# A change to a kernel

A Trainium2 kernel in Tile. Each change is traced through the code before it is run; then its result is given, and at the end why.

## The inputs

From the reference program:

~~~python
D_MODEL = 1024
BATCH = 1
SEQ = 1024
DEPTH = 2
GRID_W = 64
CTX_LEN = 256
HEAD = 64
D_RWKV = D_MODEL // 2
H_RWKV = D_RWKV // HEAD
D_CONV = D_MODEL // 4
D_FOUR = D_MODEL - D_RWKV - D_CONV
FOUR_GROUP = 64
G_FOUR = D_FOUR // FOUR_GROUP
LORA_W = 64
LORA_A = 64
LORA_G = 128
D_RWKV_IN = 3 * D_RWKV + 2 * LORA_W + 2 * LORA_A + LORA_G
RWKV_SPLITS = (D_RWKV, 2 * D_RWKV, 3 * D_RWKV, 3 * D_RWKV + LORA_W, 3 * D_RWKV + 2 * LORA_W,
               3 * D_RWKV + 2 * LORA_W + LORA_A, 3 * D_RWKV + 2 * LORA_W + 2 * LORA_A)
D_IN = D_RWKV_IN + 3 * D_CONV + D_FOUR
CONV_W = 3
N_GROUPS = 4
EXPERTS_PER_GROUP = 8
N_EXPERTS = N_GROUPS * EXPERTS_PER_GROUP
TOP_K = 2
D_EXPERT = D_MODEL // 2
MOE_BLOCK = 128
RMS_EPS = 1e-6
GN_EPS = 64e-5
kernel_name = "hybrid_rwkv7_shortconv_fourier_hmoe_dit"
_drawn_inputs = setup_inputs
def setup_inputs(seed: int = 0) -> dict:
    key = jax.random.key(seed)
    k = jax.random.split(key, 32)
    f32 = jnp.float32
    L, D = DEPTH, D_MODEL
    def nrm(i, shape, s):
        return jax.random.normal(k[i], shape, f32) * s
    return {
        "x": nrm(0, (BATCH, SEQ, D), 1.0),
        "c": nrm(1, (BATCH, D), 1.0),
        "ctx": nrm(2, (BATCH, CTX_LEN, D), 1.0),
        "c_ctx": nrm(3, (D,), 1.0),
        "ada_w": nrm(4, (L, D, 6 * D), 0.5 * D ** -0.5),
        "ada_b": nrm(5, (L, 6 * D), 0.02),
        "norm1_g": 1.0 + nrm(6, (L, D), 0.05),
        "norm2_g": 1.0 + nrm(7, (L, D), 0.05),
        "w_in": nrm(8, (L, D, D_IN), D ** -0.5),
        "mu_shift": jax.random.uniform(k[9], (L, D_RWKV_IN), f32),
        "decay_w0": jax.random.uniform(k[10], (L, 2, D_RWKV), f32, -6.0, -1.0),
        "decay_w2": nrm(11, (L, 2, LORA_W, D_RWKV), 0.5 * LORA_W ** -0.5),
        "iclr_a0": nrm(12, (L, 2, D_RWKV), 0.1),
        "iclr_a2": nrm(13, (L, 2, LORA_A, D_RWKV), 0.5 * LORA_A ** -0.5),
        "gate_g2": nrm(14, (L, LORA_G, D_RWKV), LORA_G ** -0.5),
        "k_k": 0.85 + nrm(15, (L, D_RWKV), 0.05),
        "k_a": 1.0 + nrm(16, (L, D_RWKV), 0.05),
        "r_k": nrm(17, (L, H_RWKV, HEAD), 0.1),
        "gn_w": 1.0 + nrm(18, (L, D_RWKV), 0.05),
        "gn_b": nrm(19, (L, D_RWKV), 0.02),
        "conv_w": nrm(20, (L, CONV_W, D_CONV), 0.5),
        "conv_gain": 1.0 + nrm(21, (L, D_CONV), 0.05),
        "four_gain": 1.0 + nrm(22, (L, D_FOUR), 0.05),
        "w_out": nrm(23, (L, D, D), D ** -0.5),
        "router_g_w": nrm(24, (L, D, N_GROUPS), D ** -0.5),
        "router_g_b": nrm(25, (L, N_GROUPS), 0.01),
        "router_e_w": nrm(26, (L, D, N_EXPERTS), D ** -0.5),
        "router_e_b": nrm(27, (L, N_EXPERTS), 0.01),
        "exp_gate": nrm(28, (L, N_EXPERTS, D, D_EXPERT), D ** -0.5),
        "exp_up": nrm(29, (L, N_EXPERTS, D, D_EXPERT), D ** -0.5),
        "exp_down": nrm(30, (L, N_EXPERTS, D_EXPERT, D), D_EXPERT ** -0.5),
        "final_g": 1.0 + nrm(31, (D,), 0.05),
    }
def setup_inputs(seed=0):
    import zlib
    import numpy as np
    out = dict(_drawn_inputs(seed))
    spreads = {}
    factors = {'decay_w2': 4.782,
     'iclr_a0': 5.141,
     'k_a': 2.698,
     'gn_w': 4.719,
     'gn_b': 7.865,
     'conv_gain': 3.537,
     'four_gain': 3.595,
     'router_g_b': 20.278,
     'router_e_b': 21.201,
     'norm2_g': 2.686}
    for name, (base, spread) in spreads.items():
        noise = np.random.default_rng([zlib.crc32(name.encode()), seed]).standard_normal(out[name].shape)
        drawn = base * np.exp(spread * noise) if base else spread * noise
        out[name] = __import__('jax').numpy.asarray(drawn.astype(out[name].dtype))
    for name, factor in factors.items():
        out[name] = (out[name] * factor).astype(out[name].dtype)
    return out
~~~

## The kernel

This version passes the check below. Parts that the changes do not touch are left out, as marked.

~~~python
import math
import numpy as np
from contextlib import contextmanager, nullcontext
import concourse.bass as bass
import concourse.tile as tile
import concourse.bacc as bacc
from concourse import mybir
F32 = mybir.dt.float32
F32R = mybir.dt.float32r
I32 = mybir.dt.int32
U32 = mybir.dt.uint32
AF = mybir.ActivationFunctionType
OP = mybir.AluOpType
AX = mybir.AxisListType
PSUM = bass.MemoryType.PSUM
DRAM = bass.MemoryType.DRAM
P = 128
D = 1024
L = 1024
LC = 256
T = L + LC
NT = T // P
KD = D // P
# ... lines 24 to 28 left out
C = 64
NCH = T // C
CC = math.exp(-0.5)
EPS = 1e-6
GN_EPS = 64e-5
# ... lines 34 to 40 stand in the diff
W_SCAN = (3, 3, 4)
NL, NH, NW, N2, NS = 14, 16, 9, 2, 14
HT, HC = T // 2, NCH // 2
# ... lines 44 to 49 left out
NV = _o
class Pace:
# ... lines 52 to 57 stand in the diff
            self.left = 0.0
            self.one(nullcontext())
    def start(self, stream):
        self.stream = stream
        self.cost = next(stream)
    def point(self, mm, weight):
        self.points.append((mm.ins, weight))
# ... lines 65 to 71 stand in the diff
            self.cost = self.stream.send(ctx)
        except StopIteration:
# ... lines 74 to 80 stand in the diff
        total = sum(w for _, w in points)
        for ins, w in points:
            self.left += w * n / total
            first = True
            while self.cost is not None and self.left > self.cost / 2:
                self.left -= self.cost
                self.one(self.tc.issue_after(ins) if first else nullcontext())
                first = False
    def free(self, n=1e9, until=None):
        while self.cost is not None and n > 0 and not (until and until()):
            n -= self.cost
            self.one(nullcontext())
class K:
    def __init__(self, tc, a):
        self.tc, self.nc, self.a = tc, tc.nc, a
    def vec(self, n, i=0, w=None):
        o, ww = VOFF[n]
        return self.vt[:, o + i:o + i + (w or 1)]
# ... lines 99 to 104 left out
    def wk(self, shape, dt):
        return self.sb.tile(shape, dt, name="wk", bufs=NW)
    def st(self, shape, dt):
        self.nst = (self.nst + 1) % NS
        return self.sc.tile(shape, dt, name=f"st{self.nst}", bufs=1)
# ... lines 110 to 116 stand in the diff
        first = traced[-1]
        yield
        assert self.nc.cur_bb is cur
# ... lines 120 to 126 stand in the diff
                                                                            mybir.DependencyReason.DATA), reason="in_order")
            before[i.engine] = i.name
# ... lines 129 to 132 left out
    def consts(self, pool):
        nc, a = self.nc, self.a
        self.ident = pool.tile([P, P], F32, name="ident")
# ... lines 136 to 147 left out
        self.wc = [pool.tile([P, 4, NCH], F32, name=f"wc{d}") for d in range(2)]
# ... lines 149 to 164 left out
    def ada(self, cols, wt, bt, ps, dst=None):
        nc, a = self.nc, self.a
        st = {}
# ... lines 168 to 179 left out
        def work(k, ws):
            if k == 0:
                st["ps"] = ps()
            for q, p in enumerate(part):
                nc.tensor.matmul(st["ps"][p, :], self.cc[:, k, :], ws[q // 2][:, q % 2 * 512:q % 2 * 512 + 512],
                                 start=(k == 0), stop=(k == KD - 1))
            if k < KD - 1:
                return
            b = st["b"]
            for q, (p, (l, cs)) in enumerate(zip(part, half)):
                nc.vector.tensor_tensor(b[p, :], st["ps"][p, :], b[p, :], op=OP.add)
                if dst is None:
                    nc.sync.dma_start(self.mod[l][:, cs], b[p, :])
                    continue
                pt = ps()
                for j in range(4):
                    nc.tensor.matmul(pt[:, 2 * j:2 * j + 2], b[p, j * P:(j + 1) * P], self.ident[p, p], start=True,
                                     stop=True)
                nc.vector.tensor_copy(dst[:, 4 * q:4 * q + 4].rearrange("p q s -> p (q s)"), pt[:, :8])
# ... lines 199 to 205 left out
        nc.scalar.activation(sd, ss, AF.Sqrt, bias=self.eps[:, 0:1], scale=1.0 / n)
# ... lines 207 to 209 left out
    def begin(self, l):
        tc, nc = self.tc, self.nc
        self.hp = tc.alloc_tile_pool(name="hp", bufs=1, reuse_waits="tile")
        self.hh = self.hp.tile([P, KD, T], F32R, name="hh")
        self.hl_ = self.hp.tile([P, KD, T], F32R, name="hl")
        self.n1 = tc.alloc_tile_pool(name="n1", bufs=2, reuse_waits="tile")
        self.n1p = tc.alloc_tile_pool(name="n1p", bufs=2, space=PSUM, reuse_waits="tile")
        self.am = self.n1.tile([P, 8, 2], F32, name="am", bufs=1)
        self.vt = self.vts[l]
        self.pre = {}
    def begun(self):
# ... lines 221 to 229 stand in the diff
        return wh, wl
    def scales(self):
# ... lines 232 to 235 left out
    def norm1(self, t0, xs):
        nc = self.nc
        n, w = len(xs), 1 if t0 < 2 else 0
        for k in range(KD):
# ... lines 240 to 242 left out
            hf = self.n1.tile([P, 512], F32, name="hf", bufs=3)
            if k % 2:
                nc.scalar.activation(hf[:, :n * P], ps[:, :n * P], AF.Identity, bias=self.mc[:, k, w:w + 1],
                                     scale=self.am[:, k, w:w + 1])
# ... lines 247 to 251 left out
    def start(self, x):
        nc, tc = self.nc, self.tc
        self.begin(0)
        wp = tc.alloc_tile_pool(name="ad", bufs=2, side="right", reuse_waits="tile")
        pp = tc.alloc_tile_pool(name="adp", bufs=1, space=PSUM, reuse_waits="tile")
        w_a = lambda: wp.tile([P, 1024], F32, name="w", bufs=10)
        p_a = lambda: pp.tile([P, 512], F32, name="ps", bufs=2)
        b_a = lambda: wp.tile([P, 512], F32, name="b", bufs=2)
        mc = self.ada([(0, 0), (0, D)], w_a, b_a, p_a, self.mc)
        xs = []
# ... lines 262 to 273 left out
        for t0, n in ((0, 2), (2, 4), (6, 4)):
# ... lines 275 to 278 left out
    def inproj(self, l, last):
# ... lines 280 to 283 left out
        sp = tc.alloc_tile_pool(name="ip", bufs=1, reuse_waits="tile")
        un = tc.alloc_tile_pool(name="un", bufs=1, side="right", reuse_waits="tile")
        pp = tc.alloc_tile_pool(name="ipp", bufs=1, space=PSUM, reuse_waits="tile")
        qp = tc.alloc_tile_pool(name="ipq", bufs=1, space=PSUM, reuse_waits="tile")
        up = tc.alloc_tile_pool(name="unp", bufs=1, space=PSUM, side="right", reuse_waits="tile")
        pace = Pace(tc)
        om = sp.tile([P, 15], F32, name="om")
        nc.vector.tensor_scalar(om, self.vec("mu", 0, 15), -1.0, 1.0, op0=OP.mult, op1=OP.add)
        hka = sp.tile([P, 4], F32, name="hka")
        nc.vector.tensor_scalar(hka, self.vec("ka", 0, 4), 0.5, None, op0=OP.mult)
        oka = sp.tile([P, 4], F32, name="oka")
# ... lines 295 to 307 left out
        zs = sp.tile([P, T], F32, name="zs")
        nc.gpsimd.memset(zs, 0.0)
        bk_ = [up, 2]
# ... lines 311 to 317 stand in the diff
                    for i, (w, h) in enumerate(((wh, hh), (wh, hl), (wl, hh))):
                        with (yield n / 512):
                            if ps is None:
                                ps = pp.tile([P, 512], F32, name="pb", bufs=2)
                                pace.open = True
                            mm = nc.tensor.matmul(ps[:, :n], w[:, k, :], h[:, k, c0:c0 + n], start=(k == 0 and i == 0),
                                                  stop=(k == KD - 1 and i == 2))
# ... lines 325 to 331 stand in the diff
            return un.tile([P, D], F32, name=tags[-1], bufs=2 if tags[-1] == "X" else 1)
        adas, loaded = [], []
        for c0 in (2 * D, 4 * D):
            adas += self.ada([(l, c0), (l, c0 + D)], w_a, lambda: un.tile([P, 512], F32, name="kd", bufs=2),
                             lambda: qp.tile([P, 512], F32, name="pq"))
        def between():
            while adas and len(loaded) < 3:
                loads, work = adas.pop(0)
                loaded.append((work, loads()))
            if loaded:
                work, ws = loaded.pop(0)
                work(ws)
        def evac(new):
            dst = []
            def use(ps, sl):
                if not dst:
                    dst.append(new())
                nc.scalar.activation(dst[0][:, sl], ps, AF.Copy)
# ... lines 350 to 356 stand in the diff
            zl = z[:, LC:].rearrange("p (r c) -> p r c", c=64)
            sl = zs[:, LC:].rearrange("p (r c) -> p r c", c=64)
            nc.sync.dma_start(sl[0:P:4, :, 1:], zl[0:P:4, :, :-1])
            nc.sync.dma_start(sl[1:P:4, :, :-1], zl[1:P:4, :, 1:])
            nc.sync.dma_start(zs[2:P:4, LC + 64:], z[2:P:4, LC:T - 64])
            nc.sync.dma_start(zs[3:P:4, LC:T - 64], z[3:P:4, LC + 64:])
            if ctx:
# ... lines 364 to 374 stand in the diff
            def late():
                ps = qp.tile([P, 512], F32, name="pl")
                for t in range(NT):
                    with pace.after() if t == 0 else nullcontext():
                        nc.tensor.matmul(ps[:, 2 * t:2 * t + 2], sq[:, t * P:(t + 1) * P], self.hsel2, start=True,
                                         stop=True)
                inv = sp.tile([P, NT, 2], F32, name="inv", bufs=2)
                invf = inv.rearrange("q t e -> q (t e)")
                nc.scalar.activation(invf, ps[:, :2 * NT], AF.Sqrt)
                nc.vector.tensor_scalar(invf, invf, 1e-12, None, op0=OP.max)
                nc.vector.reciprocal(invf, invf)
                invs.append(inv)
            pace.defer(Q_LATE, late)
        def heads(p, hf, k, inv):
            kk = un.tile([P, HT], F32, name="kk")
            ps = bank()
            for t in range(5):
                for e in range(2):
                    nc.tensor.matmul(ps[64 * e:64 * e + 64, t * P:(t + 1) * P],
                                     inv[:, 5 * hf + t, e:e + 1].to_broadcast([P, 64]), self.ident, start=True, stop=True)
            nc.vector.scalar_tensor_tensor(kk, k[:, hf * HT:(hf + 1) * HT], self.vec("kk", p), ps[:, :HT],
                                           op0=OP.mult, op1=OP.mult)
            return kk.rearrange("q (c t) -> q c t", t=C)
        cv = lambda t, hf: t[:, hf * HT:(hf + 1) * HT].rearrange("q (c t) -> q c t", t=C)
        flat = lambda v: v.rearrange("q c t -> q (c t)")
        def gates(p, hf, d, lw, la):
            t0 = hf * HT
            hs = slice(64 * d, 64 * d + 64)
            sg = un.tile([P, HC, C], F32, name="sg")
            aa = un.tile([P, HC, C], F32, name="aa")
            for i, (w, src, dst) in enumerate(((w2, lw, sg), (a2, la, aa))):
                ps = bank().rearrange("q (h t) -> q h t", h=2)[:, :, :320]
                for q in range(2):
                    mm = nc.tensor.matmul(ps[:, q], w[hs, p * P:(p + 1) * P],
                                          src[hs, t0 + 320 * q:t0 + 320 * (q + 1)], start=True, stop=True)
                pace.point(mm, W_GATE[i])
                nc.scalar.activation(flat(dst).rearrange("q (h t) -> q h t", h=2), ps, AF.Tanh,
# ... lines 412 to 440 stand in the diff
            else:
# ... lines 442 to 447 stand in the diff
                nc.sync.dma_start(self.prD[p][:, hf * HT:(hf + 1) * HT], flat(kds[0]))
            return ar, bk
        def attn(p, hf, d, ar, bk):
# ... lines 451 to 453 left out
            img = slice(hf * HC, (hf + 1) * HC)
            Xs = [un.tile([P, 2, HC, C], F32, name="X", bufs=2) for _ in range(2)]
            for c0, n in ((0, 4), (4, 3), (7, 3)):
# ... lines 457 to 462 left out
                pace.point(mm, W_ATTN)
                for e in range(2):
# ... lines 465 to 484 stand in the diff
                    for e in range(2):
                        h = half(e)
                        mm = nc.tensor.matmul(ps[:, e, c], left(e, c0 + c), self.ident[h, h], start=True, stop=True)
                pace.point(mm, W_ATTN)
                bt = un.tile([P, 5, P], F32, name="bt", bufs=2)
                nc.scalar.activation(bt[:, :n].rearrange("q c (e d) -> q c e d", e=2),
# ... lines 491 to 496 stand in the diff
                gt, tmp = (un.tile([P, w], F32, name=name)[:n] for w, name in ((1024, "gt"), (256, "tmp")))
            else:
                gt = new()[:n]
                gt, tmp = gt[:, :1024], gt[:, 1024:1280]
            img = self.blocks(j0, n)
            nc.sync.dma_start(gt, img)
            gt = gt.rearrange("q (i a) -> q i a", a=32)
            nc.gpsimd.memset(gt.rearrange("q s t -> q (s t)")[:, 0:1024:33], 1.0)
            for j in range(30, 0, -1):
                w = 31 - j
                tv = tmp[:, :j * w].rearrange("q (i a) -> q i a", a=w)
                eng.tensor_tensor(tv, gt[:, 0:j, j:j + 1].to_broadcast([n, j, w]),
                                  gt[:, j:j + 1, j + 1:32].to_broadcast([n, j, w]), op=OP.mult)
                eng.tensor_tensor(gt[:, 0:j, j + 1:32], gt[:, 0:j, j + 1:32], tv, op=OP.add)
            def finish():
                nc.sync.dma_start(img, gt.rearrange("q i a -> q (i a)"))
            return finish
        def merge(u, new, bank="pq"):
            p, hf, d = places[u]
# ... lines 516 to 520 left out
            for e, (r, o) in enumerate(ro):
                m = 2 * u + e
                nc.vector.memset(AM[o, :, lo], 0.0)
# ... lines 524 to 530 stand in the diff
                        with ctx:
                            nc.tensor.matmul(pq[r, c, :], AM[r, c, lo], self.ident[r, r], start=True, stop=True)
# ... lines 533 to 538 stand in the diff
                        for r, o in ro:
                            with ctx:
                                if st == 0:
# ... lines 542 to 544 left out
                            ctx = nullcontext()
                    pace.point(mm, W_MERGE)
                    for e, (r, o) in enumerate(ro):
                        if st == 0:
# ... lines 549 to 561 stand in the diff
                    for t in range(n):
                        with pace.after() if t == 0 else nullcontext():
                            nc.tensor.transpose(ps[:, t].rearrange("q e d -> q (e d)"),
                                                zo[:, (t0 + t) * P:(t0 + t + 1) * P], self.ident)
                    vt = un.tile([P, 4, 2, C], F32, name="bt", bufs=2)
                    nc.scalar.activation(vt[:, :n], ps[:, :n], AF.Copy)
# ... lines 568 to 574 stand in the diff
            z = dst[0]
            yield from project(19 + i, times(z), not last)
# ... lines 577 to 619 left out
        def fourier(i):
            f = sp.tile([P, T], F32, name="lw")
# ... lines 622 to 647 left out
                nc.tensor.matmul(ps[0:1, s * P:(s + 1) * P], pe[:, 640 + s:641 + s], cs_[0][:, 0:P], start=True, stop=True)
            xe = cs_[0][0:1, 256 * (i + 1):256 * (i + 2)].rearrange("q (s c) -> q s c", s=2)
# ... lines 650 to 669 stand in the diff
                yield from spill(i)
            yield from gate()
            ys = []
            for i in range(2):
                ys.append((yield from conv(i)))
            if bk_[1] > 1:
                yield pace.HOLD
            yield from conv_norm(ys)
            cs_.append(sp.tile([P, T], F32, name="zs"))
            nc.sync.dma_start(cs_[0][:, :256], a["dft_ch"])
            for i in range(2):
                yield from fourier(i)
        lw = []
        self.pace = pace
        units = [(p, hf, d) for p in range(2) for hf in range(2) for d in range(2)]
        units += [(p, 0, d) for p in (2, 3) for d in range(2)]
# ... lines 686 to 726 stand in the diff
        def beside():
            last_inv = inverse(14, 2, nc.gpsimd, lambda: sp.tile([P, T], F32, name="v"))
            for fin, u, n in ((inverting, 12, Q_AT[0]), (last_inv, 14, Q_AT[1])):
# ... lines 730 to 733 left out
                ms = [merge(u, lambda: sp.tile([P, T], F32, name="zs")), merge(u + 1, by_l, "pl")]
# ... lines 735 to 741 stand in the diff
            while pace.cost is not None:
                pace.feed(Q_SCAN)
# ... lines 744 to 747 left out
    def fourier2(self, last, sp, pp):
        nc, a = self.nc, self.a
        ns, nt = (1, 4) if last else (2, 5)
        xcs, st = [], {}
        def first():
# ... lines 753 to 757 left out
            st["xe"] = xe = sp.tile([1, 2, 256], F32, name="xe", bufs=1)
# ... lines 759 to 763 left out
        def finish(ps_u, v, m, n=2):
# ... lines 765 to 783 left out
            ps = pp.tile([P, 2, 256], F32, name="pl")
# ... lines 785 to 807 left out
            ps = pp.tile([P, 2, 256], F32, name="pl")
# ... lines 809 to 863 left out
        sp, pp = self.sc, self.scp
# ... lines 865 to 868 left out
        seq = [list(range(10)), [1, 0] + list(range(9, 1, -1))]
# ... lines 870 to 963 left out
    def whole(g):
        while True:
            try:
                next(g)
            except StopIteration as e:
                return e.value
    def reader(self, l):
        nc, a = self.nc, self.a
        sp, pp = self.sp, self.scp
# ... lines 973 to 1044 left out
        sp, pp = self.sp, self.pp
# ... lines 1046 to 1126 left out
        p_a = lambda: pp.tile([P, 512], F32, name="pl")
# ... lines 1128 to 1143 left out
    NOV = 18
    def router(self, last, R):
        nc, a = self.nc, self.a
        sp, pp = self.sp, self.pp
        V = nc.vector
        NOV = self.NOV
# ... lines 1150 to 1225 left out
                V.tensor_copy(R["gate"][:, t, 0:1], den[:, i])
                V.tensor_tensor(R["gate"][:, t, 1:2], den[:, i], ed[:, i], op=OP.mult)
# ... lines 1228 to 1243 left out
        def primary():
            rows(R["gat"][:, 0:NE], R["sca"][:, 0:NE], ids, 32)
        def finish():
# ... lines 1247 to 1249 left out
            ct = pp.tile([P, 32], F32, name="pl")
# ... lines 1251 to 1279 left out
            for c in range(2):
# ... lines 1281 to 1294 left out
                for i0 in range(0, m, 2):
# ... lines 1296 to 1304 left out
                    pid = pp.tile([P, NOV], F32, name="pl")
                    for i, (ro, bo) in enumerate(rb_):
                        nc.tensor.matmul(pid, ro, bo[:, :NOV], start=i == 0, stop=i == 1)
                    V.tensor_tensor(val, val, pid, op=OP.add)
# ... lines 1309 to 1315 stand in the diff
        for xg in xgs:
            nc.gpsimd.memset(xg, 0.0)
# ... lines 1318 to 1339 left out
        def turn(x, k4):
            if k4 == 0:
                x.xT = [self.wk([P, KD, P], F32R) for _ in range(2)]
            pt = pp.tile([P, 4, P], F32, name=("pl", "pm")[k4])
            for k in range(4):
                kk = k4 * 4 + k
                nc.tensor.transpose(pt[:, k, :], x.xg[:, kk * P:(kk + 1) * P], self.ident)
            self.split(x.xT[0][:, k4 * 4:k4 * 4 + 4], x.xT[1][:, k4 * 4:k4 * 4 + 4], pt)
        PASS = ((0, 0), (0, 1), (1, 0))
        def up(x, h):
# ... lines 1350 to 1353 left out
            for k in range(2):
                kk = 2 * h + k
# ... lines 1356 to 1360 left out
            x.s = self.sb.tile([P, 512], F32, name="s2", bufs=N2)
            nc.scalar.activation(x.s, x.g, AF.Sigmoid)
            nc.vector.tensor_tensor(x.s, x.s, x.g, op=OP.mult)
            nc.vector.tensor_tensor(x.s, x.s, x.u, op=OP.mult)
# ... lines 1365 to 1373 stand in the diff
            for f in range(4):
                dw = x.cut.pop(8 + f)
# ... lines 1376 to 1391 left out
        xs = {}
        def ask():
            e, i = next(asked, (None, None))
            if e is not None:
# ... lines 1396 to 1401 stand in the diff
                ask()
            x = xs[0]
            for h in range(3):
                cut(x, 2 * h, 2 * h + 1)
# ... lines 1406 to 1415 stand in the diff
                if e:
                    out(xs.pop(e - 1))
# ... lines 1418 to 1455 left out
        xts = [self.residual(xmid, t) for t in range(t0, t0 + 4)]
# ... lines 1457 to 1478 left out
    def residual(self, xmid, t):
        xt = self.wk([P, D], F32)
        self.nc.sync.dma_start(xt, xmid[t * P:(t + 1) * P, :])
        return xt
# ... lines 1483 to 1488 stand in the diff
        def row(src):
            r = self.xg()
# ... lines 1491 to 1493 left out
        xs, t0 = [], 2 if last else 0
        for t in range(2 if last else 0, NT):
# ... lines 1496 to 1502 left out
            xt = xts.pop(0) if xts else self.residual(xmid, t)
            y0 = sp.tile([P, D], F32, name="y0", bufs=5)
# ... lines 1505 to 1513 stand in the diff
            r = sp.tile([P, 1], F32, name="r")
            nc.scalar.activation(r, ss, AF.Sqrt, bias=self.eps[:, 0:1], scale=1.0 / D)
# ... lines 1516 to 1521 left out
            nc.vector.tensor_scalar(y0, xt, r, None, op0=OP.mult)
            xs.append(y0)
# ... lines 1524 to 1529 stand in the diff
    return (np.cos(ang) * scale), (np.sin(ang) * scale)
def host(inputs):
    f = lambda v: np.ascontiguousarray(np.asarray(v), dtype=np.float32)
    I = {k: np.asarray(v) for k, v in inputs.items()}
# ... lines 1534 to 1566 left out
    I = {k: np.asarray(v) for k, v in inputs.items()}
# ... lines 1568 to 1581 left out
    I = {k: np.asarray(v) for k, v in inputs.items()}
# ... lines 1583 to 1595 left out
def trace(tc, a, out):
# ... lines 1597 to 1602 left out
    k.rlD = [[dram(f"rlD{d}{e}", [NCH, P, 4, 2 * C]) for e in range(2)] for d in range(2)]
    k.abD = [dram(f"abD{d}", [NCH // 2, P, 2, 4, 2 * C]) for d in range(2)]
    k.btD = [dram(f"btD{d}", [NCH, P, 4, P]) for d in range(2)]
    k.prD, k.vT = dram("prD", [4, P, T]), dram("vT", [4, P, T])
    k.vE = [dram(f"vE{e}", [T, 256]) for e in range(2)]
    k.fD = dram("fD", [2, P, T])
    k.lgT = dram("lgT", [P, T])
# ... lines 1610 to 1615 left out
    xs = [a["x0"], dram("x1", [T, D])]
    xmid, hx = dram("xmid", [T, D]), dram("hx", [T, D])
    yb = dram("yb", [2 * T, D])
    cp = tc.alloc_tile_pool(name="const", bufs=1)
# ... lines 1620 to 1622 left out
        vts.append(cp.tile([P, NV], F32, name=f"vt{l}"))
# ... lines 1624 to 1626 left out
    R = {"gate": cp.tile([P, NT, 2], F32, name="gate"), "gat": cp.tile([P, nb], I32, name="gat"),
         "sca": cp.tile([P, nb], I32, name="sca"), "nov": cp.tile([1, 1], I32, name="nov"),
         "ovx": cp.tile([1, k.NOV], I32, name="ovx")}
    k.start(xs[0])
    for l in range(DEPTH):
        last = l == DEPTH - 1
        beside = k.inproj(l, last)
        k.sc = tc.alloc_tile_pool(name="sc", bufs=2, side="right", reuse_waits="tile")
        k.scp = tc.alloc_tile_pool(name="scp", bufs=1, space=PSUM, side="right", reuse_waits="tile")
        fill = None
        for step, _ in enumerate(k.scan(l, last)):
            if fill is None:
                if next(beside, True) is None:
                    continue
                k.sp = tc.alloc_tile_pool(name="w", bufs=2, reuse_waits="tile")
                k.lp = tc.alloc_tile_pool(name="ldp", bufs=1, reuse_waits="tile")
                k.pp = tc.alloc_tile_pool(name="wp", bufs=1, space=PSUM, reuse_waits="tile")
# ... lines 1644 to 1665 left out
        k.sc.release()
        k.sb = tc.alloc_tile_pool(name="v", bufs=2, side="right", reuse_waits="tile")
# ... lines 1668 to 1677 stand in the diff
        k.sp.release()
        if last:
            k.n1 = tc.alloc_tile_pool(name="n1", bufs=2, reuse_waits="tile")
# ... lines 1681 to 1703 left out
~~~

## The check

Each version is built for the chip and then run in the instruction-level simulator with its race detector on. The run must end, and the outputs must be finite and agree with the reference within bounds. A version can fail by a data race, a semaphore race, a deadlock, NaN or inf, wrong values, a read of memory that it has not written, or a refusal by the build. The simulator fills memory that was never written with NaN and refuses most reads of bytes that still belong to an earlier tile. Tile gives a tile its slot at its first write; tiles of one tag take their slots in the order in which the code first writes them, while other ready work may be reordered; a deadlock over slots is found when the kernel is built.

## Change 1, to the kernel above

~~~diff
--- before.py
+++ after.py
@@ -34,7 +34,8 @@
 NCK = [(0, 256), (256, 512), (768, 512)]
 SEG = [(0, LC), (LC, L)]
 W_GATE, W_ATTN, W_MERGE = (4, 16), 4, 3
-Q_FIRST, Q_UNIT, Q_TAIL, Q_SCAN, Q_LATE, Q_AT = (40, 35), ((52, 35), (49, 24)), ((40, 60, 40), (20, 60, 40)), 10, 40, (1, 8)
+Q_FIRST, Q_UNIT, Q_TAIL, Q_SCAN, Q_LATE, Q_AT = (20, 0), ((52, 35), (49, 24)), ((40, 60, 40), (20, 60, 40)), 10, 30, (1, 8)
+Q_MIX = 24
 E_AT, F_AT = (32, 3), (2, 3)
 Q_NORM = 4, 4, 0
 T_AT, R_AT = ((3, 3, 4), (2, 2, 3), (2, 1, 2)), ((7, 10), (4, 7))
@@ -52,6 +53,7 @@
     def __init__(self, tc):
         self.tc, self.points, self.left, self.later, self.last = tc, [], 0.0, [], None
         self.open = False
+        self.pinned = True
     HOLD = 1e9
     def go(self):
         if self.cost == self.HOLD:
@@ -65,7 +67,7 @@
     def defer(self, n, fn):
         self.later.append([n, fn])
     def after(self):
-        return self.tc.issue_after(self.last)
+        return nullcontext() if self.pinned else self.tc.issue_after(self.last)
     def one(self, ctx):
         cost = self.cost
         try:
@@ -74,7 +76,7 @@
             self.cost = None
         for x in self.later:
             x[0] -= cost
-        while self.later and not self.open and (self.cost is None or self.later[0][0] <= 0):
+        while self.later and (self.pinned or not self.open) and (self.cost is None or self.later[0][0] <= 0):
             self.later.pop(0)[1]()
     def feed(self, n):
         points, self.points = self.points, []
@@ -110,7 +112,7 @@
     def xg(self):
         return self.sb.tile([P, D], F32, name="xg", bufs=3)
     @contextmanager
-    def in_order(self):
+    def in_order(self, issue=False):
         tc = self.tc
         cur = self.nc.cur_bb
         traced = cur.bb.instructions
@@ -120,7 +122,7 @@
         start = next(k for k in reversed(range(len(traced))) if traced[k] is first) + 1
         before = {}
         for i in traced[start:]:
-            if i.engine == mybir.EngineType.SP:
+            if i.engine == mybir.EngineType.SP and not issue:
                 continue
             if i.engine in before:
                 tc.add_manual_dep(i, before[i.engine], mybir.DependencyInfo(mybir.DependencyClass.NoSync,
@@ -221,9 +223,13 @@
         self.n1p.release()
         self.n1.release()
     def weights(self, l, j):
+        return self.parts(self.fetch(l, j))
+    def fetch(self, l, j):
+        wr = self.hp.tile([P, KD, P], F32, name="wr")
+        self.nc.sync.dma_start(wr, self.a["w_in"][l, j])
+        return wr
+    def parts(self, wr):
         hp = self.hp
-        wr = hp.tile([P, KD, P], F32, name="wr")
-        self.nc.sync.dma_start(wr, self.a["w_in"][l, j])
         wh = hp.tile([P, KD, P], F32R, name="wh", bufs=2)
         wl = hp.tile([P, KD, P], F32R, name="wl", bufs=2)
         self.split(wh, wl, wr)
@@ -311,7 +317,8 @@
         def bank():
             return bk_[0].tile([P, 1024], F32, name="ps1", bufs=bk_[1])
         def project(j, use, ctx=True):
-            wh, wl = self.pre.pop(j) if j in self.pre else self.weights(l, j)
+            at = seq.index(j)
+            wh, wl = self.pre.pop(j)
             for c0, n in NCK if ctx else NCK[1:]:
                 ps = None
                 for k in range(KD):
@@ -325,7 +332,14 @@
                         pace.last = mm.ins
                 use(ps[:, :n], slice(c0, c0 + n))
                 pace.open = False
+                if c0 == (0 if ctx else NCK[1][0]):
+                    if at + 1 in raw:
+                        self.pre[seq[at + 1]] = self.parts(raw.pop(at + 1))
+                    if at and at + 2 < len(seq):
+                        raw[at + 2] = self.fetch(l, seq[at + 2])
                 between()
+        seq = [12, 13] + [c for p in range(4) for c in (8 + p, 4 + p, p)] + [21, 22, 14, 17, 19, 15, 18, 20, 16]
+        raw = {}
         tags = ["X", "X", "gt", "zt", "ar", "bk"]
         def w_a():
             tags.append(tags.pop(0))
@@ -350,7 +364,7 @@
             return dst, use
         def times(dst):
             return lambda ps, sl: nc.vector.tensor_tensor(dst[:, sl], dst[:, sl], ps, op=OP.mult)
-        def shifted(j, name, bufs=1, ctx=True):
+        def shifted(j, name, then, bufs=1, ctx=True):
             dst, use = evac(lambda: (un if name == "la" else sp).tile([P, T], F32, name=name, bufs=bufs))
             yield from project(j, use, ctx)
             z = dst[0]
@@ -364,11 +378,13 @@
                 nc.sync.dma_start(zs[0:P:2, 1:LC], z[0:P:2, :LC - 1])
                 nc.sync.dma_start(zs[1:P:2, :LC - 1], z[1:P:2, 1:LC])
             else:
-                nc.gpsimd.memset(z[:, :LC], 0.0)
+                nc.vector.memset(z[:, :LC], 0.0)
             ts = slice(0, T) if ctx else slice(LC, T)
-            nc.scalar.activation(z[:, ts], z[:, ts], AF.Copy, scale=om[:, j:j + 1])
-            nc.vector.scalar_tensor_tensor(z[:, ts], zs[:, ts], self.vec("mu", j), z[:, ts], op0=OP.mult, op1=OP.add)
-            return z
+            def mix():
+                nc.scalar.activation(z[:, ts], z[:, ts], AF.Copy, scale=om[:, j:j + 1])
+                nc.vector.scalar_tensor_tensor(z[:, ts], zs[:, ts], self.vec("mu", j), z[:, ts], op0=OP.mult, op1=OP.add)
+                then(z)
+            pace.defer(Q_MIX, mix)
         def norms(p, k):
             sq = sp.tile([P, T], F32, name="v")
             nc.scalar.activation(sq, k, AF.Square, scale=self.vec("kk", p))
@@ -412,29 +428,31 @@
                                      bias=wah[:, i, 4 * d + p:4 * d + p + 1], scale=0.5)
                 if i == 0:
                     nc.scalar.activation(dst, dst, AF.Copy, bias=0.5, scale=0.5)
+                yield
             rev = slice(None, None, -1) if d else slice(None)
             nc.vector.tensor_tensor_scan(flat(sg)[:, rev], rst, flat(sg)[:, rev], 0.0, op0=OP.mult, op1=OP.add)
+            return aa, sg
+        def factors(p, hf, d, k, g):
+            aa, sg = g
             E = un.tile([P, HC, C], F32, name="E")
             Ei = un.tile([P, HC, C], F32, name="Ei")
+            nc.scalar.activation(Ei, sg, AF.Exp, scale=CC)
             nc.scalar.activation(E, sg, AF.Exp, scale=-CC)
-            nc.scalar.activation(Ei, sg, AF.Exp, scale=CC)
-            return aa, E, Ei
-        def factors(p, hf, d, r, k, kk, g, kds):
-            aa, E, Ei = g
+            kd = un.tile([P, HC, C], F32, name="kd", bufs=2)
+            nc.scalar.activation(kd, aa, AF.Identity, bias=oka[:, p:p + 1], scale=hka[:, p:p + 1])
+            nc.vector.scalar_tensor_tensor(aa, aa, 1.0, Ei, op0=OP.add, op1=OP.mult)
+            nc.vector.tensor_tensor(kd, kd, cv(k, hf), op=OP.mult)
+            return aa, E, Ei, kd
+        def operands(p, hf, d, r, kk, f, kds):
+            aa, E, Ei, kd = f
             rev = slice(None, None, -1) if d else slice(None)
             e0 = 0 if d else C - 1
-            nc.vector.tensor_copy(self.wc[d][:, p, hf * HC:(hf + 1) * HC], E[:, :, e0])
-            kd = un.tile([P, HC, C], F32, name="kd", bufs=2)
-            nc.scalar.activation(kd, aa, AF.Identity, bias=oka[:, p:p + 1], scale=hka[:, p:p + 1])
-            nc.vector.tensor_tensor(kd, kd, cv(k, hf), op=OP.mult)
-            kds.append(kd)
-            nc.vector.scalar_tensor_tensor(aa, aa, 1.0, Ei, op0=OP.add, op1=OP.mult)
-            ar = un.tile([P, 2, HC, C], F32, name="ar")
             bk = un.tile([P, HC, 3, C], F32, name="bk")
+            nc.vector.scalar_tensor_tensor(bk[:, :, 1], kk[:, :, rev], 0.5, aa[:, :, rev], op0=OP.mult, op1=OP.mult)
             for e in range(2):
                 h = slice(64 * e, 64 * e + 64)
                 nc.vector.tensor_tensor(bk[h, :, 2 - 2 * e], kd[h], Ei[h], op=OP.mult)
-            nc.vector.scalar_tensor_tensor(bk[:, :, 1], kk[:, :, rev], 0.5, aa[:, :, rev], op0=OP.mult, op1=OP.mult)
+            ar = un.tile([P, 2, HC, C], F32, name="ar")
             if d == 0:
                 nc.vector.tensor_tensor(ar[:, 0, :, 1:], kk[:, :, 1:], E[:, :, :C - 1], op=OP.mult)
                 nc.vector.tensor_copy(ar[:, 0, :, 0:1], kk[:, :, 0:1])
@@ -442,6 +460,12 @@
                 nc.vector.tensor_tensor(ar[:, 0, :, 1:], kk[:, :, C - 2::-1], E[:, :, :0:-1], op=OP.mult)
                 nc.vector.tensor_copy(ar[:, 0, :, 0:1], kk[:, :, C - 1:C])
             nc.vector.tensor_tensor(ar[:, 1], cv(r, hf), E, op=OP.mult)
+            nc.vector.tensor_copy(self.wc[d][:, p, hf * HC:(hf + 1) * HC], E[:, :, e0])
+            for e in range(2):
+                h = slice(64 * e, 64 * e + 64)
+                nc.sync.dma_start(self.rlD[d][e][hf * HC:(hf + 1) * HC, h, p, :].rearrange("m q x -> q m x"),
+                                  ar[h].rearrange("q s (n c) t -> q (s n) (c t)", c=2))
+            kds.append(kd)
             if len(kds) == 2:
                 nc.vector.tensor_tensor(kds[0], kds[0], kds[1], op=OP.add)
                 nc.vector.tensor_tensor(kds[0], kds[0], cv(r, hf), op=OP.mult)
@@ -465,20 +489,19 @@
                     mv = msk[:, d, e].rearrange("q (s t) -> q s t", s=2)
                     nc.vector.tensor_tensor(Xs[e][:, :, c0:c0 + n].rearrange("q s c t -> q c s t"), ps[:, e, :n],
                                             mv[:, None].to_broadcast([P, n, 2, C]), op=OP.mult)
+                yield
             for e in range(2):
                 h, o = half(e), half(1 - e)
                 X = Xs[e]
-                sn = "q s (n c) t -> q (s n) (c t)"
-                for v, rows in ((ar[h], h), (X[o], o)):
-                    nc.sync.dma_start(self.rlD[d][e][img, rows, p, :].rearrange("m q x -> q m x"),
-                                      v.rearrange(sn, c=2))
-                nc.sync.dma_start(self.abD[d][hf * 5:hf * 5 + 5, h, 1, p, :].rearrange("n q x -> q n x"),
-                                  X[h, 1].rearrange("q (n c) t -> q n (c t)", c=2))
                 m = 2 * place[p, hf, d] + e
                 for b in range(2):
                     q = slice(32 * b, 32 * b + 32)
                     nc.sync.dma_start(self.diag(m, b), X[h, 0][q, :, q])
                 nc.sync.dma_start(self.corner(m), X[h, 0][0:32, :, 32:64])
+                nc.sync.dma_start(self.rlD[d][e][img, o, p, :].rearrange("m q x -> q m x"),
+                                  X[o].rearrange("q s (n c) t -> q (s n) (c t)", c=2))
+                nc.sync.dma_start(self.abD[d][hf * 5:hf * 5 + 5, h, 1, p, :].rearrange("n q x -> q n x"),
+                                  X[h, 1].rearrange("q (n c) t -> q n (c t)", c=2))
             for c0, n in GR:
                 ps = bank().rearrange("q (e c d) -> q e c d", e=2, d=C)
                 for c in range(n):
@@ -491,6 +514,7 @@
                                      ps[:, :, :n].rearrange("q e c d -> q c e d"), AF.Copy)
                 ch = slice(hf * HC + c0, hf * HC + c0 + n)
                 nc.sync.dma_start(self.btD[d][ch, :, p, :].rearrange("c q x -> q c x"), bt[:, :n])
+                yield
         def inverse(u0, n, eng, new=None):
             j0, n = u0 * 4 * HC, n * 4 * HC
             if new is None:
@@ -524,7 +548,7 @@
                 nc.sync.dma_start(AM[r, :, hi], self.corner(m))
                 for b, (rows, cols) in enumerate(((r, lo), (o, hi))):
                     nc.sync.dma_start(AM[rows, :, cols], self.diag(m, b))
-            def work(ctx):
+            def steps(ctx):
                 pq = qp.tile([P, 512], F32, name=bank)[:, :HC * 32].rearrange("q (u t) -> q u t", t=32)
                 for c in range(HC):
                     for r, o in ro:
@@ -533,6 +557,7 @@
                         ctx = nullcontext()
                 for r, o in ro:
                     nc.scalar.activation(XP[r], pq[r], AF.Copy)
+                yield
                 for st in range(2):
                     pq = qp.tile([P, 512], F32, name=bank)[:, :HC * 32].rearrange("q (u t) -> q u t", t=32)
                     for c in range(HC):
@@ -549,13 +574,16 @@
                             nc.scalar.activation(XP[o], pq[o], AF.Copy)
                         else:
                             nc.scalar.activation(AM[r, :, hi], pq[r], AF.Copy)
+                    if st == 0:
+                        yield
                 nc.sync.dma_start(self.abD[d][hf * 5:hf * 5 + 5, :, 0, p, :].rearrange("n q x -> q n x"),
                                   AM.rearrange("q (n c) t -> q n (c t)", c=2))
-            return work
+            return steps
         def values(p):
-            zo = yield from shifted(8 + p, "v")
-            nc.sync.dma_start(self.vT[p], zo)
-            def late():
+            def then(zo):
+                nc.sync.dma_start(self.vT[p], zo)
+                pace.defer(Q_LATE, lambda: late(zo))
+            def late(zo):
                 for t0 in range(0, NT, 4):
                     n = min(4, NT - t0)
                     ps = qp.tile([P, 512], F32, name="pl").rearrange("q (t e d) -> q t e d", e=2, d=C)
@@ -568,7 +596,7 @@
                     for e in range(2):
                         nc.sync.dma_start(self.vE[e][t0 * P:(t0 + n) * P, p * C:(p + 1) * C].rearrange(
                             "(t q) d -> q t d", q=P), vt[:, :n, e, :])
-            pace.defer(Q_LATE, late)
+            yield from shifted(8 + p, "v", then)
         def conv(i):
             dst, use = evac(lambda: sp.tile([P, T], F32, name="r", bufs=2))
             yield from project(17 + i, use, not last)
@@ -650,20 +678,26 @@
             nc.scalar.activation(xe[:, :ns].rearrange("q s c -> q (s c)"), ps[0:1, :P * ns], AF.Copy)
             nc.scalar.dma_start(self.xeD[:, :ns, i * P:(i + 1) * P], xe[:, :ns])
         def gate():
-            zo = yield from shifted(14, "v", 1, not last)
-            nc.scalar.activation(zo, zo, AF.Sigmoid)
-            nc.sync.dma_start(self.lgT, zo)
+            def then(zo):
+                nc.scalar.activation(zo, zo, AF.Sigmoid)
+                nc.sync.dma_start(self.lgT, zo)
+            yield from shifted(14, "v", then, 1, not last)
         cs_, rks, invs = [], [], []
         def streams(p):
+            ks = []
+            def key(k):
+                ks.append(k)
+                norms(p, k)
             yield from values(p)
-            k = yield from shifted(p + 4, "k", 2)
-            norms(p, k)
-            r = yield from shifted(p, "r", 2, not last)
-            rks.append((r, k))
+            yield from shifted(p + 4, "k", key, 2)
+            yield from shifted(p, "r", lambda r: rks.append((r, ks[0])), 2, not last)
         def stream():
-            lw.append((yield from shifted(12, "lw")))
-            nc.scalar.activation(lw[0], lw[0], AF.Tanh)
-            lw.append((yield from shifted(13, "la")))
+            def decay(z):
+                nc.scalar.activation(z, z, AF.Tanh)
+                lw.append(z)
+            raw[2] = self.fetch(l, seq[2])
+            yield from shifted(12, "lw", decay)
+            yield from shifted(13, "la", lw.append)
             for p in range(4):
                 yield from streams(p)
             for i in range(2):
@@ -686,41 +720,68 @@
         places = units + [(p, 1, d) for d in (1, 0) for p in (2, 3)]
         units += [(p, 1, d) for p in (2, 3) for d in (1, 0)]
         place = {v: i for i, v in enumerate(places)}
-        pace.start(stream())
-        pace.free(until=lambda: rks and invs)
-        pace.free(Q_FIRST[last])
-        zt = lambda: un.tile([P, 1024], F32, name="zt")
         x2 = lambda: un.tile([P, 1024], F32, name="X", bufs=2)
         by_l = lambda: sp.tile([P, T], F32, name="lw")
-        prev, merging = None, None
-        for u, (p, hf, d) in enumerate(units):
-            pace.free(until=lambda: len(rks) > p and len(invs) > p)
-            if merging:
-                merging(pace.after())
-                merging = None
-            g = gates(p, hf, d, *lw)
-            if prev is not None:
-                attn(*prev)
-            if u % 2 == 0:
-                kk, kds = heads(p, hf, rks[p][1], invs[p]), []
-            prev = (p, hf, d) + factors(p, hf, d, *rks[p], kk, g, kds)
-            if u % 3 == 0 and u:
-                if u > 3:
+        with self.in_order(True):
+            pace.start(stream())
+            pace.free(until=lambda: rks and invs)
+            pace.free(Q_FIRST[last])
+            n = Q_UNIT[last][0] / 52
+            def go(steps, *share):
+                for k in share:
+                    next(steps, None)
+                    pace.free(k * n)
+            merging, inverting = None, None
+            g_ = gates(*units[0], *lw)
+            go(g_, 7, 7)
+            g = self.whole(g_)
+            for u, (p, hf, d) in enumerate(units):
+                n = Q_UNIT[last][u > 9] / 52
+                pace.free(until=lambda: len(rks) > p and len(invs) > p)
+                r, k = rks[p]
+                a_ = attn(*units[u - 1], *ops) if u else iter(())
+                go(a_, 5)
+                f = factors(p, hf, d, k, g)
+                go(a_, 5, 5)
+                next(a_, None)
+                if u % 3 == 0 and u and u < 15:
+                    if inverting:
+                        inverting()
+                    inverting = inverse(u - 3, 3, nc.gpsimd)
+                elif u == 15:
                     inverting()
+                pace.free(5 * n)
+                if u % 2 == 0:
+                    kk, kds = heads(p, hf, k, invs[p]), []
+                    pace.free(2 * n)
+                go(a_, 4)
+                ops = operands(p, hf, d, r, kk, f, kds)
+                if merging:
+                    m = merging(nullcontext())
+                    go(m, 6, 6)
+                    self.whole(m)
+                else:
+                    pace.free(12 * n)
+                merging = merge(u - 6, lambda: un.tile([P, 1024], F32, name="zt")) if 6 <= u < 15 else None
                 if u < 15:
-                    inverting = inverse(u - 3, 3, nc.gpsimd)
+                    g_ = gates(*units[u + 1], *lw)
+                    go(g_, 7, 7)
+                    g = self.whole(g_)
                 else:
-                    inverting = inverse(12, 2, nc.vector, by_l)
-            if 6 <= u < 15:
-                merging = merge(u - 6, zt)
-            pace.feed(Q_UNIT[last][u > 9])
-        attn(*prev)
-        mg = [merge(9 + i, new, ("pq", "pl")[i % 2]) for i, new in enumerate((x2, x2, lambda: un.tile([P, 1024], F32, name="bk")))]
-        pace.feed(Q_TAIL[last][0])
-        pace.free(Q_TAIL[last][1])
-        for m in mg:
-            m(pace.after())
-        pace.free(Q_TAIL[last][2])
+                    pace.free(14 * n)
+            a_ = attn(*units[15], *ops)
+            go(a_, 5, 5, 5, 5, 5)
+            self.whole(a_)
+            inverting = inverse(12, 2, nc.vector, by_l)
+            mg = [merge(9 + i, new, ("pq", "pl")[i % 2]) for i, new in
+                  enumerate((x2, x2, lambda: un.tile([P, 1024], F32, name="bk")))]
+            pace.free(30)
+            for m in mg:
+                m = m(nullcontext())
+                go(m, 6, 6)
+                self.whole(m)
+            pace.free(30)
+        pace.pinned = False
         pace.points = []
         up.release()
         un.release()
@@ -735,7 +796,7 @@
                 pace.feed(Q_SCAN)
                 yield
                 for m in ms:
-                    m(pace.after())
+                    self.whole(m(pace.after()))
             qp.release()
             bk_[:] = [tc.alloc_tile_pool(name="ips", bufs=1, space=PSUM, reuse_waits="tile"), 1]
             pace.go()
@@ -1309,7 +1370,7 @@
                     yield
             rows(R["gat"][:, NE:], R["sca"][:, NE:], val, NOV)
         return route, primary, finish
-    def experts(self, l, hx, yb, R, finish, xmid, t0):
+    def experts(self, l, hx, yb, R, primary, finish, xmid, t0):
         nc, tc, a = self.nc, self.tc, self.a
         sp, pp = self.sp, self.pp
         xgs = [self.xg() for _ in range(3)]
@@ -1365,9 +1426,9 @@
         def turned(x):
             pt = pp.tile([P, 4, P], F32, name="pm")
             x.h = self.wk([P, 2, 4, P], F32R)
+            for f in range(4):
+                nc.tensor.transpose(pt[:, f, :], x.s[:, f * P:(f + 1) * P], self.ident)
             for f2 in (slice(0, 2), slice(2, 4)):
-                for f in range(f2.start, f2.stop):
-                    nc.tensor.transpose(pt[:, f, :], x.s[:, f * P:(f + 1) * P], self.ident)
                 self.split(x.h[:, 0, f2], x.h[:, 1, f2], pt[:, f2])
         def down(x):
             x.y = [pp.tile([P, 512], F32, name="pA", bufs=2) for _ in range(2)]
@@ -1396,6 +1457,7 @@
                 load(xs[e], i)
         late = finish()
         with self.in_order():
+            primary()
             for e in range(3):
                 xs[e] = slot(e)
             for _ in range(NL // 2):
@@ -1406,10 +1468,10 @@
                 ask()
             turn(x, 0)
             turn(x, 1)
-            turn(xs[1], 0)
             up(x, 0)
             cut(x, 6, 7)
             ask()
+            turn(xs[1], 0)
             cut(xs[1], 0)
             for e in range(NE):
                 x, n1, n2 = xs[e], xs.get(e + 1), xs.get(e + 2)
@@ -1483,6 +1545,7 @@
     def combine(self, l, last, xmid, yb, R, xout, xts):
         nc, a = self.nc, self.a
         sp, sb = self.n1, self.sb
+        pp = self.tc.alloc_tile_pool(name="cmb", bufs=1, space=PSUM, side="right", reuse_waits="tile")
         rw_ = {}
         if not last:
             self.scales()
@@ -1505,9 +1568,15 @@
             nc.sync.dma_start(y0, yb[t * P:(t + 1) * P, :])
             y1 = sp.tile([P, D], F32, name="y1", bufs=3)
             nc.sync.dma_start(y1, yb[T + t * P:T + (t + 1) * P, :])
-            nc.scalar.activation(y0, y0, AF.Copy, scale=R["gate"][:, t, 0:1])
-            nc.vector.scalar_tensor_tensor(y0, y1, R["gate"][:, t, 1:2], y0, op0=OP.mult, op1=OP.add)
-            nc.gpsimd.tensor_tensor(y0, y0, rw_[w], op=OP.mult)
+            dg = sb.tile([P, 512], F32, name="s2", bufs=N2)[:, :2 * P].rearrange("q (c t) -> q c t", c=2)
+            for c in range(2):
+                nc.scalar.activation(dg[:, c], self.ident, AF.Copy, scale=R["gate"][:, t, c:c + 1])
+            ps = pp.tile([P, D], F32, name="sum", bufs=2)
+            for n in range(2):
+                fs = slice(n * 512, (n + 1) * 512)
+                for c, y in enumerate((y0, y1)):
+                    nc.tensor.matmul(ps[:, fs], dg[:, c], y[:, fs], start=c == 0, stop=c == 1)
+            nc.vector.tensor_tensor(y0, ps, rw_[w], op=OP.mult)
             nc.vector.tensor_tensor(xt, xt, y0, op=OP.add)
             ss = sp.tile([P, 1], F32, name="ss")
             nc.scalar.activation(y1, xt, AF.Square, accum_out=ss)
@@ -1524,6 +1593,7 @@
             if t % 2:
                 self.norm1(t0, xs)
                 t0, xs = t + 1, []
+        pp.release()
 def dft(n, scale):
     k = np.arange(n)
     ang = 2 * np.pi * ((k[:, None] * k[None, :]) % n) / n
@@ -1668,10 +1738,9 @@
         route, primary, finish = k.router(last, R)
         with tc.issue_after(k.last_load):
             k.outproj(l, last, xs[l], xmid, hx, readout, ots, route)
-        primary()
         k.lp.release()
         k.lp = tc.alloc_tile_pool(name="lde", bufs=1, reuse_waits="tile")
-        xts = k.experts(l, hx, yb, R, finish, xmid, 2 if last else 0)
+        xts = k.experts(l, hx, yb, R, primary, finish, xmid, 2 if last else 0)
         k.scp.release()
         k.pp.release()
         k.lp.release()
~~~

### Trace

1. The diff, in order.
 - Constants: `Q_FIRST` becomes (20, 0), `Q_LATE` 30, and `Q_MIX` 24 is new.
 - `Pace`: `pinned` makes `after()` a null context and lets deferred work run inside an open matmul group.
 - `in_order(issue)`: SP instructions can also be chained.
 - `weights` splits into `fetch` (tag wr) and `parts` (wh, wl). `project` takes weights from `self.pre` and refills through `raw` and `seq`.
 - `shifted`: the mix of z and zs is deferred. The memset moves to VectorE.
 - `gates`, `attn` and merge's `steps` become generators. `factors` is cut into `factors` and `operands` (sg, aa, E, Ei, kd, ar, bk). The store of ar to rlD moves.
 - `values`, `gate`, `streams` and `stream` use callbacks.
 - The unit loop is rewritten under `in_order(True)`.
 - `experts`: `primary()` runs inside, `turned` and `turn(xs[1], 0)` move.
 - `combine`: the gate-weighted sum goes to TensorE through the new PSUM pool cmb (2 x [P, 1024]) and tag s2.

2. Weight chain. `raw[2] = self.fetch(l, seq[2])` is issued first.
 - Trip at=0: `at + 1 in raw` asks for 1, false; `if at` is false.
 - at=1: raw[2] goes through `parts`, then raw[3] is fetched.
 - at=11: raw[12] is split, raw[13] fetched.
 - at=20 fetches 22, at=21 splits it, at=22 does neither. `len(seq)` is 2+12+9 = 23.
 - wr has one slot, and each fetch is traced after the split of the previous wr. wh has two slots: at the split for at+1, project at-1 is over.
 - The chain needs `pre` to hold 12 and 13 at the start. The lines that fill it are left out; two wh slots and one wr allow exactly that.

3. With engine orders chained, can a first write precede in trace the last use of its slot's predecessor? That would be a slot cycle where the release of that slot needs anything queued behind the write on its engine. Costs are counted from `yield n / 512`: 60 per full project, 48 without context. On layer 0, `rks` fills 23 after five projects, at 323; plus 20 gives 343; the first `go(g_, 7, 7)` gives 357. Units cost 52 (even) and 50 (odd) up to u=9, so u=10 starts at 867. With n = 35/52 the shares round up to 4, 4, 4, 4, 2, 3, 5+5, 5+5, so later units cost 41 or 39.

4. Tag k (bufs 2), layer 0.
 - k of p=2 is first written at 540+12 = 552; k of p=0 is last read by `factors` of u=3, near 517.
 - k of p=3 is written at 720+12 = 732; k of p=1 is last read in u=7, at 715+5 = 720. The margin is 12 and on the right side.
 - On layer 1, `rks` fills near 312 and u=0 starts near 326, u=7 near 684. k of p=3 is written at 684+12 = 696, after the read at 688.
 - Rounding up is already in these sums, so both close.

5. Tag r (bufs 2) is shared with `conv`, which writes `name="r"`.
 - Layer 0: conv(0) is seq index 17, first write 1020+12 = 1032. It replaces r of p=2, last read by `operands` of u=13: near 989+4+8+4+3 = 1008. Closed.
 - Layer 1: the earliest first write, taking spill as 48 each, is 936+24 = 960; `operands` of u=13 is near 936. Closed.
 - conv(1) comes at 1212 or 1104, after u=15.
 - The other tiles of conv and spill are in left-out lines.

6. Tag v and deferrals. After v's project ends, mix comes at 24 and `late` at 54. k's project ends at 60, so `sq` is written at 84. Its `late` comes at 114, before the next v evacuation at 132 (120 on layer 1, with r at 48: 60+48+12). The queue tests only `later[0]`, and no later item falls due sooner here. zs is read by mix 24 after its DMAs; the next zs DMA is at least 48 later.

7. Does `free` run through HOLD? It subtracts cost without testing HOLD. Layer 0 ends the loop near 868+240 = 1108, then 20+30+30+30 gives 1218 against HOLD at 23*60 = 1380. Layer 1 ends near 1100 against at least 1224. HOLD is not reached, so fourier cannot take "lw" while gates still read it.

8. Ada work shares pq, kd and X, gt, zt, ar, bk. Two calls of `ada` give 16 items if each holds KD, one per `between()`. Layer 0 has three per project, so they end in the sixth project, before `kd`. On layer 1 calls 15 and 16 fall at 300 and 324; `kd` of unit 0 comes near 331 and `ar` near 350. The first `merging` is at u=7. Closed.

9. Unit loop.
 - `gates` yields twice; `go(g_, 7, 7)` and `whole` take the return value (aa, sg).
 - `attn` yields three times, then per GR group. GR is left out, but `bt` holds 5 chunks and HC is 10, and the five shares after u=15 fit two groups. So `go` x3, `next`, `go(a_, 4)` finishes attn(u-1), and `operands(u)` may then rewrite ar and bk.
 - `gates(u+1)` allocates sg and aa after `operands(u)` read aa. E and Ei are read last in `operands`.
 - kd's pair is consumed at odd u before the third kd. In `factors`, kd reads aa before aa is overwritten.
 - The moved ar store keeps the rows and shape: [64, 10, 128] on both sides.

10. Inverses and merges.
 - At u=3, `next(a_, None)` has issued the diagonal stores of unit 2, then `inverse(0, 3)` runs.
 - u=6 finishes it and only afterwards creates `merge(0)`. u=14 creates `merge(8)`, finished at 12. u=15 finishes places 9 to 11, which `mg` uses.
 - `inverse(12, 2)` takes "lw" after gates of unit 15 and attn of unit 15; place 13 is unit 14. `beside` sees that last `inverting`.
 - Each pq use is evacuated before its yield, so no bank is held across `pace.free`.

11. `combine`. `dg` is ident scaled by a per-partition gate, so `dg.T @ y` is gate times y.
 - Each matmul writes 512 fp32, one bank, with start at c=0 and stop at c=1. The two groups sit in different banks, and each output stays in one bank, as the Trainium skill's PSUM page requires.
 - VectorE takes one PSUM operand, `ps`, with `rw_` in SBUF. Moving the multiply off Pool also respects the rule that GpSimd cannot read PSUM.
 - Could a NaN row spread by 0*NaN? Every row of y0 and y1 already reached the old output.
 - cmb takes 4 banks; scp and pp are released first. n1p's full tag list is left out, so the PSUM total cannot be formed.

12. `experts`. `finish` yields, so `late = finish()` issues nothing; `primary()` fills gat before `slot(e)`. `turned` does four transposes into one bank before the splits read it. `turn(xs[1], 0)` still precedes `cut(xs[1], 0)`. What `rows` and the left-out load lines take is not printed.

13. Weighing. The riskiest access is the first write of k for p=3 under pinned order: it comes after the last read by 12 on layer 0 and 8 on layer 1. The line that closes it is `f = factors(p, hf, d, k, g)`, traced before that segment's `use`. A slot deadlock is the first alternative, then a PSUM refusal. No fault stands on the printed lines, so a pass is forecast.

Verdict before the run: it passes the check (chance of passing: 78 in 100).

### Result

The version passed the check. It also gave the right result on a Trainium2 chip.

## Why change 1 passed

A near version deadlocked:

~~~text
DeadlockException: Deadlock detected!
Tile zs_6048 (needed by I-6049, InstMemset from kernel.py::547) is waiting for a slot of tag 'zs' (without tag= or offset=, a tile's tag is its name) of pool 'ip' (bufs=1); all of that tag's slots are held by zs_593.
Tile k_2857 (needed by I-2858, InstActivation from kernel.py::363) is waiting for a slot of tag 'k' (without tag= or offset=, a tile's tag is its name) of pool 'ip' (bufs=2); all of that tag's slots are held by k_1383, k_2107.
[cut]
~~~

From that version to this one:

~~~diff
--- before.py
+++ after.py
@@ -35,5 +35,5 @@
 SEG = [(0, LC), (LC, L)]
 W_GATE, W_ATTN, W_MERGE = (4, 16), 4, 3
-Q_FIRST, Q_UNIT, Q_TAIL, Q_SCAN, Q_LATE, Q_AT = (40, 35), ((52, 35), (49, 24)), ((40, 60, 40), (20, 60, 40)), 10, 30, (1, 8)
+Q_FIRST, Q_UNIT, Q_TAIL, Q_SCAN, Q_LATE, Q_AT = (20, 0), ((52, 35), (49, 24)), ((40, 60, 40), (20, 60, 40)), 10, 30, (1, 8)
 Q_MIX = 24
 E_AT, F_AT = (32, 3), (2, 3)
~~~

The place that decides is tag `k` (bufs 2) on `ip`. Code rule: with `with self.in_order(True):` each engine follows trace order, so a tile's first write must not be traced before anything on that engine that the release of its slot needs; here that means after the last read of the old tile.

Layer 0, in `pace` cost: `rks` fills at 323. With 20 and the two shares of 7, unit 0 starts at 357 and unit 7 at 357 + 358 = 715, so `factors` reads the `k` of p=1 at 720. The `k` of p=3 is first written at 12·60 + 12 = 732. `Q_FIRST` = (20, 0) keeps that order.

With 40, unit 7 starts at 735 and `factors` falls at 740, after 732. The evacuation `nc.scalar.activation(dst[0][:, sl], ps, AF.Copy)` then waits for the slot. The release needs `nc.vector.tensor_tensor(kd, kd, cv(k, hf), op=OP.mult)`, whose `kd` comes from a ScalarE activation queued behind that evacuation.

The message fits: an InstActivation needs `k_2857`, held by `k_1383` and `k_2107`; likely p=3 waiting on p=1 (p=2 would be clear, 536 before 552). `zs_6048` is likely a consequence. On layer 1, 35 would give about 724 against 696; the printed part of the message does not show that.

The trace in hindsight. The forecast was right. Step 4 decided it, with the margin of 720 against 732 on layer 0 and 688 against 696 on layer 1; step 13 named the same access and a slot deadlock as the alternative. The near version moves the last read later by 20, more than that margin of 12, so it falls 8 after the first write. Left-out lines carried the fill of `pre` in step 2, the spill costs and tiles in step 5, the PSUM total in step 11 and the `rows` and load lines in step 12. The pass settles, for build and simulator, that the slots and PSUM fit and `pre` holds 12 and 13; the chip's right result was reported separately.

To carry over. When trace order is pinned per engine and a pacing constant moves work, recount for each tag whether the next tile's first write is still traced after the last read of the tile whose slot it takes, including what that read waits for on the same engine.
